# A change to a kernel

A Trainium2 kernel in raw Bass. Each change is traced through the code before it is run; then its result is given, and at the end why.

## The inputs

From the reference program:

~~~python
D_MODEL = 1024
BATCH = 1
SEQ = 1024
DEPTH = 1
CHUNK = 64
MAX_STREAM_CHUNKS = 64
POOL_WINDOWS = (2, 4, 8, 16)
POOL_GROUPS = len(POOL_WINDOWS)
D_POOL = D_MODEL // 2
POOL_GW = D_POOL // POOL_GROUPS
D_CONV = D_MODEL // 2
CONV_WIDTH = 31
N_HEADS = 8
QK_NOPE = 64
QK_ROPE = 32
V_HEAD = 64
Q_LORA = 384
KV_LORA = 256
ROPE_THETA = 10000.0
Q_BLOCK = 128
N_BRANCH = 3
OFF_CONV = D_POOL
OFF_Q = OFF_CONV + 2 * D_CONV
OFF_KV = OFF_Q + Q_LORA
OFF_KR = OFF_KV + KV_LORA
OFF_GATE = OFF_KR + QK_ROPE
D_IN = OFF_GATE + N_BRANCH * D_MODEL
IN_SPLITS = (OFF_CONV, OFF_Q, OFF_KV, OFF_KR, OFF_GATE)
N_EXPERTS = 16
N_GROUPS = 4
EXPERTS_PER_GROUP = N_EXPERTS // N_GROUPS
TOPK_GROUPS = 1
TOP_K = 2
D_EXPERT = 512
MOE_BLOCK = 128
D_PLE = 256
DEEPNORM_ALPHA = (2 * DEPTH) ** 0.25
DEEPNORM_BETA = (8 * DEPTH) ** -0.25
LN_EPS = 1e-5
RMS_EPS = 1e-6
CTX_LEN = 256
GRID_W = 64
ATTN_HEADS = 4
ATTN_HEAD_DIM = 64
ATTN_V_DIM = 2 * ATTN_HEAD_DIM
ATTN_V_W = ATTN_HEADS * ATTN_V_DIM
def setup_inputs(seed=0):
    out = dict(first_inputs(seed))
    for name, value in second_inputs(seed + 1).items():
        if name != "x":
            out[name + "_2"] = value
    return out
def setup_inputs(seed=0):
    import zlib
    import numpy as np
    out = dict(_drawn_inputs(seed))
    spreads = {}
    factors = {'conv_ln_b': 2.713,
     'q_norm_g': 3.519,
     'kv_norm_g': 3.328,
     'norm_post_ffn_2': 4.045,
     'lambda_q2_2': 5.23,
     'lambda_k2_2': 3.92,
     'subln_g_2': 2.773}
    for name, (base, spread) in spreads.items():
        noise = np.random.default_rng([zlib.crc32(name.encode()), seed]).standard_normal(out[name].shape)
        drawn = base * np.exp(spread * noise) if base else spread * noise
        out[name] = jnp.asarray(drawn.astype(out[name].dtype))
    for name, factor in factors.items():
        out[name] = (out[name] * factor).astype(out[name].dtype)
    return out
~~~

## The kernel

This version passes the check below. Parts that the changes do not touch are left out, as marked.

~~~python
from contextlib import ExitStack
import numpy as np
import concourse.bass as bass
from concourse import mybir
F32 = mybir.dt.float32
I32 = mybir.dt.int32
F32R = mybir.dt.float32r
ALU = mybir.AluOpType
ACT = mybir.ActivationFunctionType
AX = mybir.AxisListType.X
P = 128
S = 1024
D = 1024
NT = S // P
ND = D // P
HALF = 512
# ... lines 17 to 19 left out
NH1, NOPE, ROPE, VH = 8, 64, 32, 64
QD = NOPE + ROPE
TAPS = 31
PADZ = 32
PADU = 16
WINDOWS = (2, 4, 8, 16)
NE, NG, EPG = 16, 4, 4
# ... lines 27 to 34 left out
NDN = 4
GATE_W = 3 * ND * P
LAM_INIT = 0.8 - 0.6
BIG = 1e30
COLS = {}
def _columns():
    at = 0
# ... lines 42 to 55 left out
BASE = 2560
UPPER = BASE + 20672
class Chain:
    def __init__(self, eng, sem, start=0):
        self.eng, self.sem, self.start, self.n = eng, sem, start, 0
    def did(self, ins):
        ins.then_inc(self.sem, 1)
        self.n += 1
    def wait(self):
        self.eng.wait_ge(self.sem, self.start + self.n)
    def step(self, ins):
        self.did(ins)
        self.wait()
class Core:
    def __init__(self, nc, ctx, ins, out):
        self.nc, self.ins, self.out = nc, ins, out
        self.regions = {}
        self.loaded = nc.alloc_semaphore("constants_loaded")
# ... lines 74 to 76 left out
        self.ps = ctx.enter_context(nc.psum_tensor("banks", [P, 8, HALF], F32))
    def open_upper(self, ctx, name, dt=F32, first=UPPER, end=ARENA):
        self.regions[first] = end, ctx.enter_context(self.nc.sbuf_tensor(name, [P, end - first], dt))
    def place(self, at, *shape, parts=P, dt=None):
        n = int(np.prod(shape))
        first, end, tensor = 0, UPPER, self.arena
        for x in self.regions:
            if first < x <= at:
                first, (end, tensor) = x, self.regions[x]
        assert at + n <= end, (at, shape)
        v = tensor[0:parts, at - first:at - first + n]
        if dt is not None:
            v = v.bitcast(dt)
        if len(shape) == 2:
            v = v.rearrange("p (a b) -> p a b", a=shape[0])
        elif len(shape) == 3:
            v = v.rearrange("p (a b c) -> p a b c", a=shape[0], b=shape[1])
        return v
    def col(self, name, a=0, b=None):
        at, n = COLS[name]
        return self.arena[:, at + a:at + (n if b is None else b)]
    def semaphore(self, name):
        sem = self.nc.alloc_semaphore(name)
        self.used.append(sem)
        return sem
# ... lines 102 to 129 left out
    got = core.loaded
# ... lines 131 to 152 left out
    for out, turn in ((sin_arg, 0.0), (cos_arg, 0.25)):
        chain.step(v.tensor_scalar(out, ang, float(1 / two_pi), turn, ALU.mult, ALU.add))
        chain.step(v.tensor_scalar(out, out, magic, magic, ALU.add, ALU.subtract))
    for out, turn, tmp in ((sin_arg, 0.0, pos_i.bitcast(F32)), (cos_arg, 0.25, pos_i.bitcast(F32))):
# ... lines 157 to 161 left out
def norm_and_modulation(core, x_at, xhat_dram, hT, at, mod_dram, trig_dram):
    nc, ps = core.nc, core.ps
    sem = lambda n: core.semaphore("n1_" + n)
    loaded = [sem(f"loaded{i}") for i in range(NT)]
    (w_loaded, stats, rstd_done, xhat_done, turned, taken, stored, steps, pool_steps, b_loaded, act_ready,
     done, mod_taken, mod_stored, pos_loaded, trig_args, trig) = map(
# ... lines 168 to 177 left out
    row = core.place(at, HALF)
    bias = core.place(at + HALF, HALF)
# ... lines 180 to 185 left out
    with nc.Block() as block:
# ... lines 187 to 247 left out
        def _(a):
# ... lines 249 to 254 left out
            for b in range(2):
# ... lines 256 to 258 left out
                for k in range(ND):
                    n = ND * b + k
                    a.wait_ge(turned, n + 1)
                    a.activation(hT[:, k, b * HALF:(b + 1) * HALF], ps[:, n % 6, :], ACT.Identity,
                                 bias=core.col("ln_in_b", k, k + 1),
                                 scale=core.col("ln_in_g", k, k + 1)).then_inc(taken, 1)
# ... lines 265 to 271 left out
class Taps:
    def __init__(self, v, core, m, tapped, made=None):
        self.v, self.core, self.z, self.acc, self.tapped = v, core, m["z"], m["acc"], tapped
        self.made = list(made or [0] * 4)
        self.base = list(self.made)
    def one(self, ch):
        v, core, k = self.v, self.core, self.made[ch]
        acc = self.acc[:, ch, :]
        src = self.z[:, ch, k + PADZ - TAPS + 1:k + PADZ - TAPS + 1 + S]
# ... lines 281 to 290 left out
        for _ in range(n):
# ... lines 292 to 299 left out
        for _ in range(SLOT):
# ... lines 301 to 303 left out
def first_projections(core, m):
    nc, ps, hT, u, z, acc, lat = core.nc, core.ps, m["hT"], m["u"], m["z"], m["acc"], m["lat"]
    sem = lambda n: core.semaphore("in_" + n)
    loaded, high_made, low_made, taken = ([sem(f"{n}{i}") for i in range(2)] for n in (
        "w", "high", "low", "taken"))
    done, cleared, h_high, h_low = map(sem, ("done", "cleared", "h_high", "h_low"))
# ... lines 310 to 312 left out
    at = m["split"]
# ... lines 314 to 318 left out
    with nc.Block() as block:
# ... lines 320 to 353 left out
        def _(a):
# ... lines 355 to 375 left out
            def keep(i, dst, first, shift, more):
                for j in range(2):
                    a.wait_ge(done, i * 2 + j + 1)
                    core.waited(a)
                    for c in range(2):
                        at = shift + c * HALF
                        t = a.activation(dst[:, bass.ds(i * 2 + (j - 2 * first), 1), at:at + HALF],
                                         ps[:, 2 * j + c:2 * j + c + 1, :], ACT.Copy)
                    t.then_inc(taken[j], 1)
                    if more:
                        split(i + 1, j)
# ... lines 387 to 392 left out
        def _(v):
            def low(k):
                v.wait_ge(h_high, k + 1)
                v.tensor_tensor(rounded(hl[:, k, :]), hT[:, k, :], plain(hh[:, k, :]),
                                ALU.subtract).then_inc(h_low, 1)
            def split(i, j):
                v.wait_ge(high_made[j], i + 1)
                v.tensor_tensor(rounded(fl(wl[j])), fl(w[j]), plain(fl(wh[j])),
                                ALU.subtract).then_inc(low_made[j], 1)
# ... lines 402 to 424 left out
                for j in range(2):
                    if i + 1 < NPAIR:
                        split(i + 1, j)
                    taps.some(SLOT)
# ... lines 429 to 436 stand in the diff
        sp.dma_start(dst, src[bass.ds(h, 1)].rearrange("a r s -> (a r) s")).then_inc(got, 16)
    sp.dma_start(k[NOPE:QD], m["kr"]).then_inc(got, 16)
KSWAP, UQ, QSWAP, UKV, UV, POOLED, UNITS = 0, 1, 7, 9, 13, 17, 21
def evicted(n):
# ... lines 441 to 445 left out
def heads_and_branches(core, m):
    nc, ps, lat, u, acc, vt = core.nc, core.ps, m["lat"], m["u"], m["acc"], m["vt"]
    sem = lambda n: core.semaphore("hb_" + n)
# ... lines 449 to 451 left out
    (uq_loaded, ukv_loaded, pw_loaded, trig_loaded, rows_stored, squared, geared, summed, rooted, inverted, scaled,
     made, turned, levels, pooled, mixed, added, centred, squared_c, var_summed, var_rooted, var_inverted, normed,
     shaped, pool_steps) = map(sem, (
         "uq_loaded", "ukv_loaded", "pw_loaded", "trig_loaded", "rows_stored", "squared", "geared", "summed",
         "rooted", "inverted", "scaled", "made", "turned", "levels", "pooled", "mixed", "added", "centred",
         "squared_c", "var_summed", "var_rooted", "var_inverted", "normed", "shaped", "pool_steps"))
    at = m["free"]
    def take(*shape, parts=P):
        nonlocal at
        n = int(np.prod(shape))
        at += n
        return core.place(at - n, *shape, parts=parts)
    t1, t2 = take(PADU + S), take(PADU + S)
    wp, ksw = take(4, P), take(S, parts=ROPE)
    qsw = [take(S) for _ in range(2)]
    wuq, wukv = take(3, 6 * P), take(2, 2 * HALF)
    sin_t, cos_t = take(S), take(S)
    st, qraw, more, rs = ([take(S) for _ in range(2)] for _ in range(4))
    sq = [st[0], st[1], qraw[0], more[0], more[1]]
    sqc = [*more, take(S), take(S)]
    halves = lambda t: t.rearrange("p (a b) -> p a b", a=2)
    col = lambda t, c: t[:, c * HALF:(c + 1) * HALF]
    dest = {KSWAP: ksw, UQ + 4: qraw[0], UQ + 5: qraw[1], QSWAP: qsw[0], QSWAP + 1: qsw[1]}
    sent = [*range(UQ, UQ + 4), *range(UKV, UKV + 4)]
    for x, n in enumerate(sent):
        dest[n] = st[x % 2]
    bank = lambda n: 4 + 2 * (n % 2)
    first_taps = taps_made()
    def wait_evicted(eng, n):
        who, count = evicted(n)
        eng.wait_ge(out[who], count)
    with nc.Block() as block:
        @block.sync
        def _(sp):
            sp.dma_start(wuq, core.ins["w_uq_k"]).then_inc(uq_loaded, 16)
            for g in range(P // 16):
                here = slice(16 * g, 16 * g + 16)
                for dst, x in ((sin_t, 1 + g % 2), (cos_t, 0)):
                    sp.dma_start(dst[here].rearrange("f (b n) -> f b n", n=P),
                                 m["trig"][x].rearrange("(b f) n -> f b n", f=16)).then_inc(trig_loaded, 16)
# ... lines 492 to 500 left out
            sp.dma_start(m["kr"], lat[0:ROPE, 5, :]).then_inc(rows_stored, 16)
            store(4)
            store(5)
            for g in range(2):
                sp.wait_ge(turned, g + 2)
                sp.dma_start(m["qr"][g], qraw[g]).then_inc(rows_stored, 16)
            store(6)
            store(7)
            sp.wait_ge(made, POOLED)
            sp.wait_ge(rows_stored, 16 * 3)
# ... lines 511 to 519 stand in the diff
                b = bank(n)
                if n >= 2:
                    wait_evicted(pe, n - 2)
# ... lines 523 to 527 left out
            def sums(b, tiles, ready, first):
                for k, rows in enumerate(tiles):
                    pe.wait_ge(ready, first + k + 1)
                    for c in range(2):
                        t = pe.matmul(ps[:, b + c, :], core.col("ones"), col(rows, c), start=(k == 0),
                                      stop=(k == len(tiles) - 1), skip_group_check=True)
                return t
            unit(KSWAP, 1, lambda k, c: core.col("swap")[0:ROPE, 0:ROPE],
                 lambda k, c: col(lat[0:ROPE, 5, :], c), ROPE)
            sums(0, sq[0:3], squared, 0).then_inc(summed, 1)
            sums(2, sq[3:5], squared, 3).then_inc(summed, 1)
# ... lines 539 to 555 left out
            sums(2, sqc, squared_c, 0).then_inc(var_summed, 1)
# ... lines 557 to 569 left out
        def _(a):
            def evict(n):
                src = ps[:, bank(n):bank(n) + 2, :]
# ... lines 573 to 586 left out
            def root(dst, b, n, eps, done):
                a.activation(halves(dst), ps[:, b:b + 2, :], ACT.Sqrt, bias=core.col(eps),
                             scale=1.0 / n).then_inc(done, 1)
# ... lines 590 to 605 left out
            for k in range(4):
                a.wait_ge(normed, k + 1)
                a.activation(acc[:, k, :], acc[:, k, :], ACT.Silu, bias=core.col("conv_ln_b", k, k + 1),
                             scale=core.col("conv_ln_g", k, k + 1)).then_inc(shaped, 1)
# ... lines 610 to 613 left out
        def _(v):
# ... lines 615 to 626 left out
            def invert(x, ready, count, done):
                v.wait_ge(ready, count)
                v.reciprocal(rs[x], rs[x]).then_inc(done, 1)
# ... lines 630 to 658 left out
            for k in range(4):
                v.wait_ge(centred, k + 1)
                v.tensor_tensor(acc[:, k, :], acc[:, k, :], rs[0], ALU.mult).then_inc(normed, 1)
        @block.gpsimd
        def _(g):
# ... lines 664 to 683 left out
            rope(lat[0:ROPE, 5, :], ksw, ROPE)
            for x in range(2):
                wait_evicted(g, QSWAP + x)
                rope(qraw[x], qsw[x], P)
def latent_attention(core, m):
# ... lines 689 to 720 stand in the diff
                g.tensor_copy(rounded(hh[:, x, :]), hT[:, x, :]).then_inc(h_high, 1)
                g.wait_ge(h_high, x + 1)
                g.tensor_tensor(rounded(hl[:, x, :]), hT[:, x, :], plain(hh[:, x, :]),
# ... lines 724 to 835 stand in the diff
    sem = lambda n: core.semaphore("mg_" + n)
    p_loaded, stored = ([sem(f"{n}{i}") for i in range(2)] for n in ("p", "stored"))
    g_loaded = m["wg_loaded"]
    high_made, low_made, gates_made, gated, made, used, ready, steps = map(sem, (
        "high", "low", "gates_made", "gated", "made", "used", "ready", "steps"))
    GW, PW, NU, NB = GATE_W, 12 * P + 4, 6, 3
    piece = lambda t, b: t[:, b * ND * P:(b + 1) * ND * P]
    hh, hl = m["hh"], m["hl"]
    at = m["split"]
    wh, wl = core.place(at, GW), core.place(at + GW, GW)
    at = m["free"]
# ... lines 847 to 849 left out
    wg = m["wg"]
# ... lines 851 to 853 left out
    with nc.Block() as block:
        @block.sync
        def _(sp):
# ... lines 857 to 863 stand in the diff
            def store(it, j):
# ... lines 865 to 871 stand in the diff
                    load(it + 1, j)
            store(last, 0)
            store(last, 1)
# ... lines 875 to 877 left out
        def _(pe):
            with pe.Fori(0, ND // 2) as it:
                for j in range(2):
                    n0 = it * (2 * NU) + j * NU
                    for n in range(NU):
                        c, b = n // 3, n % 3
                        if c == 0:
                            pe.wait_ge(low_made, it * (2 * NB) + j * NB + b + 1)
# ... lines 886 to 903 left out
        def _(a):
            def split(it, j):
                a.wait_ge(g_loaded[j], it * 16 + 16)
                for b in range(NB):
                    a.activation(rounded(piece(wh, b)), piece(wg[j], b), ACT.Copy).then_inc(high_made, 1)
            split(0, 0)
            def turn(it, j, nxt):
                n0 = it * (2 * NU) + j * NU
                a.wait_ge(p_loaded[j], it * 16 + 16)
                for n in range(NU):
                    b = n % 3
                    a.wait_ge(gates_made, n0 + n + 1)
                    a.wait_ge(used, n0 + n + 9)
                    a.activation(sg[(n + j * NU) % NSG], ps[:, n, :], ACT.Sigmoid,
                                 bias=wp[j][:, 12 * P + b:12 * P + b + 1]).then_inc(gated, 1)
                if nxt:
                    split(*nxt)
# ... lines 921 to 926 left out
        def _(v):
            v.sem_inc(used, 2 * NU)
            def split(it, j):
                for b in range(NB):
                    v.wait_ge(high_made, it * (2 * NB) + j * NB + b + 1)
                    v.tensor_tensor(rounded(piece(wl, b)), piece(wg[j], b), plain(piece(wh, b)),
                                    ALU.subtract).then_inc(low_made, 1)
            split(0, 0)
            def turn(ch, it, j, nxt):
# ... lines 936 to 967 left out
def flat2(ps, b):
    return ps[:, b:b + 2, :].rearrange("p a b -> p (a b)")
def output_and_norm(core, m):
    nc, ps = core.nc, core.ps
    sem = lambda n: core.semaphore("og_" + n)
# ... lines 973 to 979 left out
    at = m["low"]
# ... lines 981 to 985 left out
    at = m["st_at"]
    st, mv, rstd = core.place(at, 12), core.place(at + 12, 2), core.place(at + 16, 1)
    at = m["split"]
# ... lines 989 to 995 left out
    with nc.Block() as block:
# ... lines 997 to 1042 left out
        def _(pe):
# ... lines 1044 to 1056 left out
            def turn(n):
                pe.wait_ge(h_ready, n + 1)
                if n:
                    pe.wait_ge(moved, n)
                for k in range(ND):
                    t = pe.transpose(ps[:, 2 + k // 4, (k % 4) * P:(k % 4 + 1) * P],
                                     b[f"h{n % 2}"][:, k * P:(k + 1) * P], core.col("ident"))
                t.then_inc(turned, 1)
# ... lines 1065 to 1107 left out
        def _(v):
# ... lines 1109 to 1133 left out
            def keep(n):
                v.wait_ge(routed, n + 1)
                v.tensor_copy(m["logits"][:, n * NE:(n + 1) * NE], ps[:, 4, 0:NE]).then_inc(kept, 1)
# ... lines 1137 to 1160 left out
    nc, ps = core.nc, core.ps
    sem = lambda n: core.semaphore("rt_" + n)
# ... lines 1163 to 1166 left out
    at = m["free"]
    def take(*shape):
        nonlocal at
        n = int(np.prod(shape))
        at += n
        return core.place(at - n, *shape)
    aff, sel, tmp, selm, oh1, oh2, pick, rank = (take(NT, NE) for _ in range(8))
    pair, gs = take(NT * NG), take(NT * NG)
    keep, gtmp = take(NT, NG), take(NT, NG)
    peak, wk, off = take(NT), take(NT, 2), take(NT + 1, NE)
    nb, pend, pstart = take(NE), take(NE), take(NE)
# ... lines 1178 to 1180 left out
    place, lane = take(2 * NT), take(P)
    above, in_block, in_row = take(2 * NT, NBLK + 1), take(2 * NT, NBLK), take(2 * NT, P)
    row, bias, both = take(2, HALF), take(2, HALF), take(ND, 2)
# ... lines 1184 to 1310 left out
def grouped_experts(core, m):
    nc, ps = core.nc, core.ps
    sem = lambda n: core.semaphore("e1_" + n)
    NU, NS, W = 4, 6, 2 * D
    loaded = [sem(f"slab{s}") for s in range(NS)]
    high_made = {True: sem("high_up"), False: sem("high_down")}
    low_made = {True: sem("low_up"), False: sem("low_down")}
# ... lines 1318 to 1323 left out
    at = m["low"]
    def take(*shape, dt=None):
        nonlocal at
        n = int(np.prod(shape))
        at += n
        return core.place(at - n, *shape, dt=dt)
# ... lines 1330 to 1333 left out
    at = UPPER
# ... lines 1335 to 1345 left out
            def load(j, up):
                e = sp.value_load(plan[0:1, bass.ds(j, 1)], min_val=0, max_val=NE - 1)
                need = sp.value_load(plan[0:1, bass.ds(j + NBLK, 1)], min_val=0, max_val=1)
                src = core.ins["exp_up_k"] if up else core.ins["exp_down_k"]
                for s in slabs[up]:
                    c = (s - slabs[up][0]) * W
                    sp.wait_ge(low_made[up], count(up, j, s))
                    core.waited(sp)
                    sp.dma_start(raw[s], src[bass.ds(e, 1), :, c:c + W].rearrange("a p n -> (a p) n"),
                                 cond=need, bounds_check="skip_entire_dma").then_inc(loaded[s], 16)
# ... lines 1356 to 1468 left out
            def step(j, more):
                if more:
                    for s in range(NU - 1):
                        split(j + 1, s)
                silu(j)
                if more:
                    move_x(j + 1)
                    split(j + 1, NU - 1)
                move_h(j)
                if not isinstance(j, int) or j:
                    take_y(j - 1)
                for s in range(NU, NS):
                    split(j, s)
# ... lines 1482 to 1507 left out
            def step(j, more):
                if more:
                    for s in range(NU - 1):
                        split(j + 1, s)
                gate(j)
                if more:
                    move_x(j + 1)
                    split(j + 1, NU - 1)
                move_h(j)
                for s in range(NU, NS):
                    split(j, s)
# ... lines 1519 to 1523 left out
    nc, ps, xnT = core.nc, core.ps, m["xnT"]
    sem = lambda n: core.semaphore("ce_" + n)
# ... lines 1526 to 1538 left out
    at = m["free"]
    def take(*shape, dt=None):
        nonlocal at
        n = int(np.prod(shape))
        if at < UPPER < at + n:
            at = UPPER
        at += n
        return core.place(at - n, *shape, dt=dt)
# ... lines 1547 to 1551 left out
    at = early["rest"]
# ... lines 1553 to 1557 left out
    at = UPPER + 2 * D
# ... lines 1559 to 1562 left out
    at = m["split"]
# ... lines 1564 to 1829 left out
def second_projections(core, m):
    nc, ps, xnT = core.nc, core.ps, m["xnT"]
    sem = lambda n: core.semaphore("p2_" + n)
    loaded, taken = ([sem(f"{n}{i}") for i in range(2)] for n in ("w", "taken"))
    (x_high, x_low, high_made, low_made, done, tables, swapped, sined, cosined, added, gated, steps) = map(sem, (
        "x_high", "x_low", "high", "low", "done", "tables", "swapped", "sined", "cosined", "added", "gated", "steps"))
    w = [core.place(m["free"] + i * D, ND, P) for i in range(2)]
    at = m["split"]
# ... lines 1838 to 1841 left out
    q, k, v1, u, gb = (m[n] for n in ("q", "k", "v", "u2", "gb"))
# ... lines 1843 to 1847 left out
    NU, NR, MIXED, V = len(units), 8, 12, 20
    turned = [dst for _, dst, _ in units[:NR]]
# ... lines 1850 to 1902 left out
            def take(n):
                _, dst, width = units[n]
                if dst is None:
                    return
                j = n % 2
                a.wait_ge(done, n + 1)
                if n == V:
                    a.wait_ge(added, NR)
                    a.wait_ge(gated, 4)
                a.activation(dst, ps[:, 3 * j:3 * j + 3, :].rearrange("p a b -> p (a b)")[:, 0:width], ACT.Copy)\
                 .then_inc(taken[j], 1)
# ... lines 1914 to 1967 left out
    nc, ps = core.nc, core.ps
    q, k, v1, vt = (m[n] for n in ("q", "k", "v", "v2"))
    qa, ql, ka, o = m["qa"], m["ql"], m["ka"], m["o2"]
    sem = lambda n: core.semaphore("da_" + n)
    scored, biased, exped, k_high, k_low, q_high, q_low, q_copied = ([sem(f"{n}{i}") for i in range(2)] for n in (
        "scored", "biased", "exped", "k_high", "k_low", "q_high", "q_low", "q_copied"))
    v_turned, v_moved, k_split, q_split = ([sem(f"{n}{h}") for h in range(NH2)] for n in (
        "v_turned", "v_moved", "k_split", "q_split"))
    combined, turned, moved, summed, kept, steps, gained, squared, normed, pool_steps = map(sem, (
        "combined", "turned", "moved", "summed", "kept", "steps", "gained", "squared", "normed", "pool_steps"))
    e, at_ = m["e2"], m["a2"]
    at = m["free_too"]
    def take(*shape):
        nonlocal at
        n = int(np.prod(shape))
        at += n
        return core.place(at - n, *shape)
    G = NH2 * NT
    nb, den, inv, ratio = take(4), take(4), take(4), take(4)
# ... lines 1987 to 1992 left out
    where = lambda g: (g // NT, g % NT)
# ... lines 1994 to 2049 left out
            def sums(g):
                h, _ = where(g)
                pe.wait_ge(moved, 3 * g + 3)
                for t in range(NK2):
                    own = at_[g % 2][t // 8]
                    ins = pe.matmul(ps[:, 7, 0:P], own[:, t % 8, :], vt[t // 8][:, t % 8, h * P:(h + 1) * P],
                                    start=(t == 0), stop=(t == NK2 - 1), skip_group_check=True)
                ins.then_inc(summed, 1)
# ... lines 2058 to 2090 left out
            def bias(g, i):
                x = 2 * (g % 2) + i
                v.wait_ge(scored[i], g + 1)
                v.tensor_reduce(nb[:, x:x + 1], rows[i], AX, ALU.max, negate=True).then_inc(biased[i], 1)
# ... lines 2095 to 2106 left out
            def keep(g):
                h, i = where(g)
                x = 2 * (g % 2)
                v.wait_ge(summed, g + 1)
                v.tensor_scalar(o[:, h, i * P:(i + 1) * P], ps[:, 7, 0:P], inv[:, x:x + 1], None,
                                ALU.mult).then_inc(kept, 1)
# ... lines 2113 to 2134 left out
            def exp(g, i):
                x = 2 * (g % 2) + i
                a.wait_ge(biased[i], g + 1)
                if g >= 2:
                    if i == 0:
                        a.wait_ge(combined, g - 1)
                    else:
                        a.wait_ge(turned, 3 * (g - 1))
                a.activation(e[g % 2][:, i, :], rows[i], ACT.Exp, bias=nb[:, x:x + 1],
                             accum_out=den[:, x:x + 1]).then_inc(exped[i], 1)
            def move(g, r):
                lo, hi = GROUPS[r]
                a.wait_ge(turned, 3 * g + r + 1)
                if g >= 2:
                    a.wait_ge(summed, g - 1)
                a.activation(at_[g % 2][r // 2][:, lo % 8:lo % 8 + hi - lo, :],
                             ps[:, BANK[r], 0:(hi - lo) * P].rearrange("p (a b) -> p a b", b=P), ACT.Copy)\
                 .then_inc(moved, 1)
# ... lines 2153 to 2213 left out
    nc, ps = core.nc, core.ps
    sem = lambda n: core.semaphore("mo_" + n)
# ... lines 2216 to 2219 left out
     turned, moved, routed, kept, steps, pool_steps, ff_cleared) = map(sem, (
         "zeroed", "staged", "made", "squared", "rooted", "taken", "h_ready",
         "h_squared", "h_rooted", "x_ready", "turned", "moved", "routed", "kept", "steps",
         "pool_steps", "ff_cleared"))
    o_turned, o_moved, router_loaded = map(sem, ("o_turned", "o_moved", "router"))
# ... lines 2225 to 2228 left out
    at = m["split"]
    def take(*shape):
        nonlocal at
        n = int(np.prod(shape))
        at += n
        return core.place(at - n, *shape)
# ... lines 2235 to 2239 left out
    at = UPPER
# ... lines 2241 to 2415 left out
    nc, ps = core.nc, core.ps
    sem = lambda n: core.semaphore("ec_" + n)
    centred, exped, ready, turned, steps, chosen, back, kept, flipped = map(sem, (
        "centred", "exped", "ready", "turned", "steps", "chosen", "back", "kept", "flipped"))
    at = m["free"]
    HT, NP = NT // 2, 2 * NE
    def take(n, parts=P, dt=None):
        nonlocal at
        at += n
        return core.place(at - n, n, parts=parts, dt=dt)
# ... lines 2426 to 2485 left out
def chosen_experts(core, m):
    nc, ps = core.nc, core.ps
    sem = lambda n: core.semaphore("e2_" + n)
    raw, loaded = m["ring"], m["ring_loaded"]
    (high_made, low_made, used, gathered, x_turned, x_high, x_low, silu_done, h_ready,
     h_turned, h_high, h_low, y_ready, added, h_loaded) = map(sem, (
         "high", "low", "used", "gathered", "x_turned", "x_high", "x_low", "silu_done",
         "h_ready", "h_turned", "h_high", "h_low", "y_ready", "added", "h_loaded"))
    at = m["free"]
    def take(*shape, dt=None):
        nonlocal at
        n = int(np.prod(shape))
        at += n
        return core.place(at - n, *shape, dt=dt)
    x, sg, h, yo = take(D), take(FE2), take(FE2), take(D)
    at = m["split"]
# ... lines 2502 to 2511 left out
    with nc.Block() as block:
        @block.sync
        def _(sp):
            for n, (kind, e, k) in enumerate(slabs):
                if n < RAW:
                    continue
                src = core.ins["gate_up2"][e * ND + k] if kind == "up" else core.ins["down2"][e * NDN + k]
# ... lines 2519 to 2675 left out
def last_residual(core, m):
    nc = core.nc
    sem = lambda n: core.semaphore("lr_" + n)
    loaded = [sem(f"loaded{i}") for i in range(NT)]
    squared, rooted, ready, stored, pool_steps, scaled = map(sem, (
        "squared", "rooted", "ready", "stored", "pool_steps", "scaled"))
    at = m["free"]
# ... lines 2683 to 2687 left out
    with nc.Block() as block:
# ... lines 2689 to 2697 left out
        def _(a):
            for i in range(NT):
# ... lines 2700 to 2702 left out
                a.activation(sq, ff[i], ACT.Square, accum_out=ss[:, i:i + 1]).then_inc(squared, 1)
# ... lines 2704 to 2717 left out
def build(nc, ins, out):
    with ExitStack() as ctx:
        core = Core(nc, ctx, ins, out)
        small = NCOLS
        def keep(*shape, **kw):
            nonlocal small
            n = int(np.prod(shape))
            small += n
            assert small <= BASE, small
            return core.place(small - n, *shape, **kw)
        def at(x):
            return BASE + x
        def run(stage, *args):
            stage(core, *args)
        dram = core.scratch
        m = {
            "xhat": dram("xhat", [NT, P, D]), "h1": dram("h1", [NT, P, D]),
            "qn": dram("q_nope", [4, P, S]),
            "qr": dram("q_rope", [2, P, S]), "kn": dram("k_nope", [4, P, S]),
            "kr": dram("k_rope", [ROPE, S]), "trig": dram("trig", [3, P, P]), "mod": dram("modulation", [2, 6 * D]),
            "y1": dram("y1", [NBLK, P, D]),
            "h2": dram("h2", [NT, P, D]), "h3": dram("h3", [NT, P, D]), "xn": dram("xn", [NT, P, D]),
            "ff": dram("ff", [NT, P, D]), "merged": dram("merged", [ND, P, S]),
            "logits": keep(P), "weights": keep(2 * NT), "dest": keep(2 * NT, dt=I32),
            "plan": keep(3 * NBLK, dt=I32),
            "slot_token": keep(NBLK, dt=I32), "mod_cols": keep(4 * ND), "tiny": keep(4), "neg_lam": keep(1),
            "logits2": keep(P), "ec_weight": keep(NE), "ec_token": keep(NE, dt=I32),
# ... lines 2745 to 2752 left out
        m["oT"] = core.place(at(12352), 4, S)
        run(load_constants)
        with ExitStack() as own:
            core.open_upper(own, "upper_norm")
            run(norm_and_modulation, at(8192), m["xhat"], m["hT"], UPPER, m["mod"], m["trig"])
        lat_end = at(27008)
        kind = ExitStack()
        core.open_upper(kind, "upper_latent", F32, UPPER, lat_end)
        m["lat"] = core.place(UPPER, 6, S)
        m["w_at"], m["acc_at"] = lat_end, at(16576)
        with ExitStack() as own:
            m["split"] = at(29056)
            core.open_upper(own, "upper_tiles", F32, lat_end, m["split"])
# ... lines 2766 to 2778 stand in the diff
        core.open_upper(kind, "upper_split_h", F32R, lat_end, m["free"])
        m["hh"], m["hl"] = core.place(lat_end, ND, S), core.place(lat_end + ND * S, ND, S)
        m["wg"] = [core.place(at(0) + i * GATE_W, GATE_W) for i in range(2)]
# ... lines 2782 to 2787 stand in the diff
        core.open_upper(kind, "upper_split_gates", F32R, m["split"])
        run(merge, m)
        kind.close()
        core.regions = {}
        kind = ExitStack()
        ada_end = at(29056)
        core.open_upper(kind, "upper_output", F32, UPPER, ada_end)
        m["low"], m["split"], m["wr_at"], m["st_at"] = at(0), ada_end, at(20480), at(28864)
        m["ada"] = [core.place(x, ND, HALF) for x in (at(12288), at(16384), UPPER, at(24768))]
# ... lines 2797 to 2799 left out
        core.regions = {UPPER: core.regions[UPPER]}
# ... lines 2801 to 2806 left out
        core.regions = {}
        m["y_stored"] = core.semaphore("y_stored")
        first = at(15364)
        m["early"] = {
# ... lines 2811 to 2816 left out
            "h_loaded": [core.semaphore(f"early_h{i}") for i in range(2)],
            "p_loaded": [core.semaphore(f"early_p{i}") for i in range(2)],
            "gate_loaded": [core.semaphore(f"early_gate{i}") for i in range(4)],
# ... lines 2820 to 2829 left out
        core.regions = {}
# ... lines 2831 to 2926 left out
def kernel(**inputs):
# ... lines 2928 to 2931 left out
    at = {"pool": 0, "a": 512, "gate": 1024, "cq": 1536, "ckv": 1920, "kr": 2176, "gates": 2208}
# ... lines 2933 to 2949 left out
    row = (axis // 64).astype(np.float32)[:, None] * inv
# ... lines 2951 to 2984 left out
    ins = {k: nc.dram_tensor("in_" + k, v.shape, I32 if v.dtype == np.int32 else F32,
                             kind="ExternalInput").ap() for k, v in arrays.items()}
# ... lines 2987 to 2990 left out
~~~

## The check

Each version is built for the chip and then run in the instruction-level simulator with its race detector on. The run must end, and the outputs must be finite and agree with the reference within bounds. A version can fail by a data race, a semaphore race, a deadlock, NaN or inf, wrong values, a read of memory that it has not written, or a refusal by the build. The simulator fills memory that was never written with NaN and refuses most reads of bytes that still belong to an earlier tile.

## Change 1, to the kernel above

~~~diff
--- before.py
+++ after.py
@@ -429,8 +429,8 @@
             assert taps.made == taps_made(), (taps.made, taps_made())
             for ch in range(4):
                 v.wait_ge(tapped[ch], taps.made[ch])
-def load_heads(sp, m, h, j):
-    q, k, got = m["q1"][j], m["k1"][j], m["q_loaded"][j]
+def load_heads(sp, m, h, x, j):
+    q, k, got = m["q1"][x][j], m["k1"][x][j], m["q_loaded"][x][j]
     for dst, src in ((q[0:NOPE], m["qn"].rearrange("t (h r) s -> (t h) r s", h=2)),
                      (q[NOPE:QD], m["qr"].rearrange("t (h r) s -> (t h) r s", h=4)),
                      (k[0:NOPE], m["kn"].rearrange("t (h r) s -> (t h) r s", h=2))):
@@ -511,9 +511,9 @@
             for q in stored:
                 sp.wait_ge(q, 16 * 4)
             for j in range(2):
-                load_heads(sp, m, j, j)
+                load_heads(sp, m, j, 0, j)
             for j in range(2):
-                sp.wait_ge(m["q_loaded"][j], 16 * 4)
+                sp.wait_ge(m["q_loaded"][0][j], 16 * 4)
         @block.tensor
         def _(pe):
             def unit(n, kk, lhs, rhs, rows=P):
@@ -689,32 +689,29 @@
     nc, ps, vt, oT = core.nc, core.ps, m["vt"], m["oT"]
     sem = lambda n: core.semaphore("at_" + n)
     q_loaded = m["q_loaded"]
-    scored, biased, exped, turned, moved, summed, normed, steps, o_turned, o_moved, h_high, h_low = map(sem, (
-        "scored", "biased", "exped", "turned", "moved", "summed", "normed", "steps", "o_turned",
-        "o_moved", "h_high", "h_low"))
-    q, k = m["q1"], m["k1"]
+    scored, biased, exped, normed, turned, moved, summed, kept, steps, h_high, h_low = map(sem, (
+        "scored", "biased", "exped", "normed", "turned", "moved", "summed", "kept", "steps", "h_high", "h_low"))
     at = UPPER + 4 * S
     e = [core.place(at + i * S, S) for i in range(2)]
     tiny = core.place(at + 2 * S, 16)
-    at = m["free"]
-    pt = [core.place(at + i * S, NT, P) for i in range(2)]
-    o = core.place(at + 2 * S, NT, NH1 * VH)
+    pt = [core.place(m["free"] + i * S, NT, P) for i in range(2)]
     hT, hh, hl = m["hT"], m["hh"], m["hl"]
     mx, nb, den, rec = (tiny[:, 4 * i:4 * i + 4] for i in range(4))
     scale = float(QD) ** -0.5
     N = 2 * NT
+    G = N * NH1 // 2
+    where = lambda g: (g // N, g % N // 2, g % 2)
     with nc.Block() as block:
         @block.sync
         def _(sp):
-            with sp.Fori(1, NH1 // 2) as it:
+            sp.wait_ge(h_low, ND)
+            for it in range(1, NH1 // 2):
+                if it >= 2:
+                    sp.wait_ge(scored, N * (it - 1))
                 for j in range(2):
-                    sp.wait_ge(scored, it * N + (NT * j + NT))
-                    load_heads(sp, m, it * 2 + j, j)
-            sp.wait_ge(h_low, ND)
-            for j in range(2):
-                sp.dma_start(m["wg"][j], core.ins["merge_w"][j][:, 0:GATE_W]).then_inc(m["wg_loaded"][j], 16)
-            for j in range(2):
-                sp.wait_ge(m["wg_loaded"][j], 16)
+                    load_heads(sp, m, 2 * it + j, it % 2, j)
+            sp.dma_start(m["wg"][0], core.ins["merge_w"][0][:, 0:GATE_W]).then_inc(m["wg_loaded"][0], 16)
+            sp.wait_ge(m["wg_loaded"][0], 16)
         @block.gpsimd
         def _(g):
             for x in range(ND):
@@ -724,112 +721,99 @@
                                 ALU.subtract).then_inc(h_low, 1)
         @block.tensor
         def _(pe):
-            pe.sem_inc(scored, N)
-            pe.sem_inc(turned, 2)
-            pe.sem_inc(summed, 2)
-            with pe.Fori(0, NH1 // 2) as it:
-                def scores(n):
-                    i, j = n % NT, n // NT
-                    if i == 0:
-                        pe.wait_ge(q_loaded[j], it * 64 + 64)
-                    pe.wait_ge(exped, it * N + n + 1)
-                    keys = (i + 1) * P
-                    for c in range(0, keys, HALF):
-                        wd = min(HALF, keys - c)
-                        t = pe.matmul(ps[:, 2 * (n % 2) + c // HALF, 0:wd], q[j][:, i * P:(i + 1) * P],
-                                      k[j][:, c:c + wd], start=True, stop=True)
-                    t.then_inc(scored, 1)
-                def turn(n):
-                    i = n % NT
-                    pe.wait_ge(exped, it * N + n + 3)
-                    pe.wait_ge(moved, it * N + n)
-                    for t in range(i + 1):
-                        ins = pe.transpose(ps[:, 4 + t // 4, (t % 4) * P:(t % 4 + 1) * P],
-                                           e[n % 2][:, t * P:(t + 1) * P], core.col("ident"))
-                    ins.then_inc(turned, 1)
-                def sums(n):
-                    i, j = n % NT, n // NT
-                    pe.wait_ge(moved, it * N + n + 1)
-                    pe.wait_ge(normed, it * N + n + 3)
-                    for t in range(i + 1):
-                        ins = pe.matmul(ps[:, 6 + n % 2, 0:VH], pt[n % 2][:, t, :],
-                                        vt[:, t, bass.ds(it * (2 * VH) + j * VH, VH)],
-                                        start=(t == 0), stop=(t == i))
-                    ins.then_inc(summed, 1)
-                scores(0)
-                scores(1)
-                for n in range(N):
-                    turn(n)
-                    if n + 2 < N:
-                        scores(n + 2)
-                    if n:
-                        sums(n - 1)
-                sums(N - 1)
-            for i in range(NT):
-                pe.wait_ge(normed, NH1 * NT + 4)
-                if i >= 2:
-                    pe.wait_ge(o_moved, i - 1)
-                for t in range(4):
-                    ins = pe.transpose(ps[:, i % 2, t * P:(t + 1) * P], o[:, i, t * P:(t + 1) * P],
-                                       core.col("ident"))
-                ins.then_inc(o_turned, 1)
+            def scores(g):
+                it, i, j = where(g)
+                x = it % 2
+                if i == 0:
+                    pe.wait_ge(q_loaded[x][j], 64 * (it // 2 + 1))
+                if g >= 2:
+                    pe.wait_ge(exped, g - 1)
+                keys = (i + 1) * P
+                for c in range(0, keys, HALF):
+                    wd = min(HALF, keys - c)
+                    t = pe.matmul(ps[:, 2 * j + c // HALF, 0:wd], m["q1"][x][j][:, i * P:(i + 1) * P],
+                                  m["k1"][x][j][:, c:c + wd], start=True, stop=True)
+                t.then_inc(scored, 1)
+            def turn(g):
+                _, i, j = where(g)
+                pe.wait_ge(normed, g + 1)
+                if g:
+                    pe.wait_ge(moved, g)
+                for t in range(i + 1):
+                    ins = pe.transpose(ps[:, 4 + t // 4, (t % 4) * P:(t % 4 + 1) * P],
+                                       e[j][:, t * P:(t + 1) * P], core.col("ident"))
+                ins.then_inc(turned, 1)
+            def sums(x):
+                it, i, _ = where(2 * x)
+                pe.wait_ge(moved, 2 * x + 2)
+                if x >= 2:
+                    pe.wait_ge(kept, x - 1)
+                for t in range(i + 1):
+                    for j in range(2):
+                        h = 2 * it + j
+                        ins = pe.matmul(ps[64 * j:64 * j + 64, 6 + x % 2, 0:P], vt[:, t, h * VH:(h + 1) * VH],
+                                        pt[j][:, t, :], start=(t == 0), stop=(t == i), skip_group_check=True)
+                ins.then_inc(summed, 1)
+            scores(0)
+            scores(1)
+            for g in range(G):
+                turn(g)
+                if g + 2 < G:
+                    scores(g + 2)
+                if g % 2:
+                    sums(g // 2)
         @block.vector
         def _(v):
-            v.sem_inc(normed, 4)
-            per = 3 * N
-            with v.Fori(0, NH1 // 2) as it:
-                c = Chain(v, steps, it * per)
-                def bias(n):
-                    i = n % NT
-                    v.wait_ge(scored, it * N + n + 1 + N)
-                    row = ps[:, 2 * (n % 2):2 * (n % 2) + 2, :].rearrange("p a b -> p (a b)")
-                    c.step(v.memset(row[0:64, i * P + 64:(i + 1) * P], -BIG))
-                    c.step(v.reduce_max(mx[:, n % 2:n % 2 + 1], row[:, 0:(i + 1) * P], AX))
-                    v.tensor_scalar(nb[:, n % 2:n % 2 + 1], mx[:, n % 2:n % 2 + 1], -scale, None,
-                                    ALU.mult).then_inc(biased, 1)
-                def normalise(n):
-                    i, j, x = n % NT, n // NT, n % 4
-                    v.wait_ge(summed, it * N + n + 3)
-                    c.step(v.reciprocal(rec[:, x:x + 1], den[:, x:x + 1]))
-                    v.tensor_scalar(o[:, i, bass.ds(it * (2 * VH) + j * VH, VH)],
-                                    ps[:, 6 + n % 2, 0:VH], rec[:, x:x + 1], None,
-                                    ALU.mult).then_inc(normed, 1)
-                bias(0)
-                bias(1)
-                for n in range(N):
-                    if n + 2 < N:
-                        bias(n + 2)
-                    if n:
-                        normalise(n - 1)
-                normalise(N - 1)
-                assert c.n == per
-            for i in range(NT):
-                v.wait_ge(o_turned, i + 1)
-                v.tensor_copy(oT[:, :, i * P:(i + 1) * P],
-                              ps[:, i % 2, :].rearrange("p (a b) -> p a b", a=4)).then_inc(o_moved, 1)
+            c = Chain(v, steps)
+            def bias(g):
+                _, i, j = where(g)
+                v.wait_ge(scored, g + 1)
+                row = flat2(ps, 2 * j)
+                c.step(v.memset(row[0:64, i * P + 64:(i + 1) * P], -BIG))
+                c.step(v.reduce_max(mx[:, j:j + 1], row[:, 0:(i + 1) * P], AX))
+                v.tensor_scalar(nb[:, j:j + 1], mx[:, j:j + 1], -scale, None, ALU.mult).then_inc(biased, 1)
+            def normalise(g):
+                _, i, j = where(g)
+                v.wait_ge(exped, g + 1)
+                c.step(v.reciprocal(rec[:, j:j + 1], den[:, j:j + 1]))
+                row = e[j][:, 0:(i + 1) * P]
+                v.tensor_scalar(row, row, rec[:, j:j + 1], None, ALU.mult).then_inc(normed, 1)
+            def keep(x):
+                it, i, _ = where(2 * x)
+                v.wait_ge(summed, x + 1)
+                v.tensor_copy(oT[:, it, i * P:(i + 1) * P], ps[:, 6 + x % 2, 0:P]).then_inc(kept, 1)
+            bias(0)
+            bias(1)
+            normalise(0)
+            for g in range(G):
+                if g + 1 < G:
+                    normalise(g + 1)
+                if g + 2 < G:
+                    bias(g + 2)
+                if g % 2 == 0 and g:
+                    keep(g // 2 - 1)
+            keep(G // 2 - 1)
         @block.scalar
         def _(a):
-            a.sem_inc(exped, 2)
-            with a.Fori(0, NH1 // 2) as it:
-                def exp(n):
-                    i = n % NT
-                    a.wait_ge(biased, it * N + n + 1)
-                    a.wait_ge(turned, it * N + n + 1)
-                    a.wait_ge(normed, it * N + n + 1)
-                    row = ps[:, 2 * (n % 2):2 * (n % 2) + 2, :].rearrange("p a b -> p (a b)")
-                    a.activation(e[n % 2][:, 0:(i + 1) * P], row[:, 0:(i + 1) * P], ACT.Exp,
-                                 bias=nb[:, n % 2:n % 2 + 1], scale=scale,
-                                 accum_out=den[:, n % 4:n % 4 + 1]).then_inc(exped, 1)
-                exp(0)
-                for n in range(N):
-                    i = n % NT
-                    if n + 1 < N:
-                        exp(n + 1)
-                    a.wait_ge(turned, it * N + n + 3)
-                    a.wait_ge(summed, it * N + n + 1)
-                    src = ps[:, 4:6, :].rearrange("p a b -> p (a b)")
-                    a.activation(pt[n % 2].rearrange("p a b -> p (a b)")[:, 0:(i + 1) * P],
-                                 src[:, 0:(i + 1) * P], ACT.Copy).then_inc(moved, 1)
+            def exp(g):
+                _, i, j = where(g)
+                a.wait_ge(biased, g + 1)
+                if g >= 2:
+                    a.wait_ge(turned, g - 1)
+                a.activation(e[j][:, 0:(i + 1) * P], flat2(ps, 2 * j)[:, 0:(i + 1) * P], ACT.Exp,
+                             bias=nb[:, j:j + 1], scale=scale, accum_out=den[:, j:j + 1]).then_inc(exped, 1)
+            def move(g):
+                _, i, j = where(g)
+                a.wait_ge(turned, g + 1)
+                if g >= 2:
+                    a.wait_ge(summed, g // 2)
+                a.activation(pt[j].rearrange("p a b -> p (a b)")[:, 0:(i + 1) * P], flat2(ps, 4)[:, 0:(i + 1) * P],
+                             ACT.Copy).then_inc(moved, 1)
+            exp(0)
+            for g in range(G):
+                if g + 1 < G:
+                    exp(g + 1)
+                move(g)
 def merge(core, m):
     nc, ps = core.nc, core.ps
     branch = (m["poolT"], m["acc"], m["oT"])
@@ -857,7 +841,8 @@
             def load(it, j, gates=True):
                 t = it * 2 + j
                 if gates:
-                    sp.wait_ge(low_made, t * NB - NB)
+                    if not isinstance(it, int):
+                        sp.wait_ge(low_made, t * NB - NB)
                     sp.dma_start(wg[j], core.ins["merge_w"][t][:, 0:GW]).then_inc(g_loaded[j], 16)
                 sp.wait_ge(used, it * (2 * NU) + j * NU + 1)
                 sp.dma_start(wp[j], core.ins["merge_w"][t][:, GW:GW + PW]).then_inc(p_loaded[j], 16)
@@ -865,7 +850,7 @@
                 sp.wait_ge(ready, it * 4 + 2 * j + 2)
                 sp.dma_start(m["merged"][it * 2 + j], out[j]).then_inc(stored[j], 16)
             load(0, 0, False)
-            load(0, 1, False)
+            load(0, 1)
             with sp.Fori(0, last) as it:
                 for j in range(2):
                     store(it, j)
@@ -2766,13 +2751,14 @@
             core.open_upper(own, "upper_split_in", F32R, m["split"])
             run(first_projections, m)
         core.regions = {UPPER: core.regions[UPPER]}
-        m["vt"] = core.place(at(12352), NT, HALF)
-        m["q1"] = [core.place(UPPER + i * 2 * S, S, parts=QD) for i in range(2)]
-        m["k1"] = [core.place(UPPER + i * 2 * S + S, S, parts=QD) for i in range(2)]
-        m["q_loaded"] = [core.semaphore(f"heads_q{i}") for i in range(2)]
+        sets = [UPPER, at(4096)]
+        m["q1"] = [[core.place(x + i * 2 * S, S, parts=QD) for i in range(2)] for x in sets]
+        m["k1"] = [[core.place(x + i * 2 * S + S, S, parts=QD) for i in range(2)] for x in sets]
+        m["q_loaded"] = [[core.semaphore(f"heads_q{x}{i}") for i in range(2)] for x in range(2)]
         with ExitStack() as own:
             core.open_upper(own, "upper_heads", F32, lat_end)
             m["free"] = lat_end
+            m["vt"] = core.place(at(45440), NT, HALF)
             run(heads_and_branches, m)
         core.regions = {UPPER: core.regions[UPPER]}
         m["free"] = at(43392)
@@ -2782,6 +2768,7 @@
         m["wg_loaded"] = [core.semaphore(f"gates_w{i}") for i in range(2)]
         with ExitStack() as own:
             core.open_upper(own, "upper_attention", F32, m["free"])
+            m["vt"] = core.place(at(45440), NT, HALF)
             run(latent_attention, m)
         del core.regions[m["free"]]
         m["hT_at"], m["free"], m["split"] = at(0), UPPER, m["free"]
~~~

### Trace

1. Hunks in order.
 - `load_heads` gains a set index `x`; `q1`, `k1`, `q_loaded` become `[x][j]`.
 - `heads_and_branches` preloads set 0.
 - `latent_attention` is rewritten: Python loops, heads paired by `where(g)`, probabilities normalised before the transpose, `oT` written directly. PSUM banks 0-3 hold scores, 4-5 transposes, 6-7 sums. `o`, `o_turned`, `o_moved` go, and `kept` is new.
 - `merge` now loads `wg[1]` itself.
 - `build` places set 1 at `at(4096)` and moves `vt` from `at(12352)` to `at(45440)`, once in "upper_heads" and again in "upper_attention".

2. Head loads. Set 1 covers at(4096)..at(8192), and `wg[0]` covers at(0)..at(3072). Could a load overwrite `hT` while GpSimd still splits it? `sp.wait_ge(h_low, ND)` comes first, and `h_low` reaches 8 only after all eight subtractions, so whatever part of `hT` lies there is finished. For it=1, set 1 receives 4*16=64. For it=2, set 0 waits `scored` 16, which means all scores of it=0 are complete. For it=3, set 1 waits `scored` 32. PE waits `64 * (it // 2 + 1)`: 64, 64, 128, 128. Each reload of a set comes after the scores that waited for its previous 64, so increments of two loads do not mix. Closed by `sp.wait_ge(scored, N * (it - 1))`.

3. Score banks. `scores(g)` writes banks 2j and 2j+1 after `exped >= g-1`, so exp(g-2), the last reader, is complete. `bias(g)` waits `scored` g+1 and `exp(g)` waits `biased` g+1. For g=63: i=7, keys=1024, two 512-column matmuls, within the bank limit. `nb[j]` is rewritten in bias(g) after scores(g), which already followed exp(g-2). Closed.

4. `e`, `den`, `rec`. Could exp(g) overwrite `e[j]` under turn(g-2)? It waits `turned >= g-1`, exactly the completion of turn(g-2). That turn followed `normed >= g-1`, so normalise(g-2) has finished with `den` and `rec`. The reciprocal is followed by `c.step`'s wait before its use as a scalar operand, which the Trainium skill requires on VectorE. Closed.

5. Transposes and sums. turn(g) waits `normed` g+1 and `moved` g, so banks 4-5 are drained. move(g) waits `summed >= g//2`, so sums(g//2-1) has left `pt[j]`. sums(x) waits `moved` 2x+2 and `kept` x-1, so keep(x-2) has left bank 6+x%2.
 Do the two interleaved accumulation groups clear each other? Head j=0 writes partitions 0-63 and j=1 writes 64-127. The Trainium skill's PSUM page says that a first matmul clears the bits of its bank and the quadrants it writes, so quadrants 0-1 and 2-3 are independent. M=64 at output partition 64 with K=128 is a column-tile position. The result is [64 value columns, 128 queries], which fits `oT[:, it, ...]` with partition 64j+d. Closed.

6. Progress of attention.
 - PE: scores0, scores1, turn0, scores2, turn1, scores3, sums0, turn2, scores4.
 - Vector: bias0, bias1, norm0, norm1, bias2, norm2, bias3, norm3, bias4, keep0.
 - Scalar: exp0, exp1, move0, exp2, move1, exp3.
 exp2 needs bias2, which needs scores2, which needs turn0, which needs norm0. sums0 needs move1, after exp2. turn2 needs norm2 and move1; exp3 needs bias3 and turn1. Middle trip g=4: norm5 needs exp5, exp5 needs turn3; bias6 needs scores6 after turn4; keep1 needs sums1, issued before turn4. At the end, g=62 does norm63 and keep30, then keep31 waits `summed` 32. No cycle.

7. Merge. `load(0, 1)` skips the `low_made` wait because `it` is an int, loads `wg[1]` and gives `g_loaded[1]` 16, which `split(0,1)` awaits. `used` starts at 12 against a need of 7. The old k/q set 1 is dead after the attention block. In the loop `it + 1` is a register expression, so its wait stays. Closed.

8. New `vt` during `heads_and_branches`. `vt` takes 8*512=4096 words from at(45440). `m["free"] = lat_end` is at(27008), so `vt` occupies offsets 18432..22528 from lat_end. Does `take` stay below 18432? Summing the printed takes:
 - t1, t2: 0..2080; wp: ..2592; ksw: ..3616; qsw: ..5664
 - wuq: ..7968; wukv: ..10016; sin_t, cos_t: ..12064
 - st: ..14112; qraw: ..16160; more: ..18208
 - rs[0]: 18208..19232; rs[1]: 19232..20256
 - sqc[2]: 20256..21280; sqc[3]: 21280..22304
 So `vt` shares bytes with most of `rs[0]`, all of `rs[1]`, `sqc[2]` and `sqc[3]`, on the same partitions. The former `vt` at at(12352) was outside this area.

9. Are the lifetimes disjoint? `vt` must survive from the eviction of units UV (13..16) to attention's last sums. Scratch use: `root` writes an `rs` tile, `v.reciprocal(rs[x], rs[x])` rewrites it, `sums(2, sqc, squared_c, 0)` reads all four `sqc` tiles, and Vector ends with `v.tensor_tensor(acc[:, k, :], acc[:, k, :], rs[0], ALU.mult)`. The `sqc` tiles and, in its last use, `rs[0]` serve the convolution norm and are live late in the block.
 If the V units are evicted before the norm's scratch is written, the squares and roots land on `vt`. If they are evicted around it, they land on `rs[0]`, which Vector reads in its last loop.
 Harmless order would need every eviction of V that touches `rs[0]` after `normed`, and of the rest after the variance sums.

10. What orders them? PE's `wait_evicted(pe, n - 2)` orders an eviction only against the unit two later; evictions of UV+2 and UV+3 are awaited only by POOLED units. Those two write vt rows t=4..7, offsets 20480..22528, on `sqc[2]` and `sqc[3]`. The printed waits of the norm (such as `centred` and `normed`) name no V eviction. Before the change no such wait was needed, since the buffers were disjoint, and this hunk adds none.
 The eviction lines and the writer of `sqc` are left out, so which engine meets which first is not shown. Evictions go to more than one engine through `out[who]`, while Vector reads `rs[0]`.

11. Second placement of `vt`. In "upper_attention" at(45440) follows `pt` (at(43392)..at(45440)) and ends at(49536), exactly where the former `o` ended, so space holds. The bytes are those "upper_heads" wrote, read through another tensor name; nothing printed between touches them. Whether the simulator objects to the new owner is not shown, and it would come later than step 9's conflict.

12. Weighing. Attention itself closes in steps 2 to 6. The serious fault is `vt` laid over live `rs` and `sqc` scratch with no added wait. The forecast is an unordered access pair on those bytes inside `heads_and_branches`. If hidden waits happen to serialise them, destroyed values or squares would give wrong numbers instead; a pass needs an accidental safe order.

Verdict before the run: it fails with a data race (chance of passing: 17 in 100).

### Result

The version failed with a data race.

~~~text
RaceCondition: Single-core race (core 0)
WRITE(upper_heads) without proper synchronization with prior op READ(upper_heads) which is DVE instruction #236, but this WRITE is only synchronized with DVE instructions through #233.
Prior Instruction I-1500 : DVE TensorTensor wait:S[hb_centred]>=4 out=[dt.float32@arena_set+22208:[[23232, 128], [1, 1024]]] in=[dt.float32@arena_set+22208:[[23232, 128], [1, 1024]], dt.float32@upper_heads_set+18208:[[22528, 128], [1, 1024]]] op=AluOpType.mult  update:S[hb_normed]++1
Current Instruction I-1418 : ACT Activation wait:S[hb_made]>=14 out=[dt.float32@upper_heads_set+18432:[[22528, 128], [1, 1024]]] in=[dt.float32@banks_set+3072:[[4096, 128], [1, 1024]], 0, 1, 0] func=ActivationFunctionType.Copy  update:S[hb_out_act]++1
~~~

## Trying a fix

Steps 8 to 10 found it: `hb_out_act`'s eviction writes `vt` at 18432, inside `rs[0]` (18208), which the `hb_normed` multiply reads. `vt` needs at(12352) in this block, yet `keep` fills `oT` there during attention, so it must then be copied to at(45440).

~~~diff
--- before.py
+++ after.py
@@ -690,6 +690,7 @@
     sem = lambda n: core.semaphore("at_" + n)
     q_loaded = m["q_loaded"]
-    scored, biased, exped, normed, turned, moved, summed, kept, steps, h_high, h_low = map(sem, (
-        "scored", "biased", "exped", "normed", "turned", "moved", "summed", "kept", "steps", "h_high", "h_low"))
+    scored, biased, exped, normed, turned, moved, summed, kept, steps, h_high, h_low, vt_moved = map(sem, (
+        "scored", "biased", "exped", "normed", "turned", "moved", "summed", "kept", "steps", "h_high", "h_low",
+        "vt_moved"))
     at = UPPER + 4 * S
     e = [core.place(at + i * S, S) for i in range(2)]
@@ -705,4 +706,5 @@
         @block.sync
         def _(sp):
+            sp.dma_start(vt, m["vt_from"]).then_inc(vt_moved, 16)
             sp.wait_ge(h_low, ND)
             for it in range(1, NH1 // 2):
@@ -746,4 +748,6 @@
             def sums(x):
                 it, i, _ = where(2 * x)
+                if x == 0:
+                    pe.wait_ge(vt_moved, 16)
                 pe.wait_ge(moved, 2 * x + 2)
                 if x >= 2:
@@ -2759,5 +2763,5 @@
             core.open_upper(own, "upper_heads", F32, lat_end)
             m["free"] = lat_end
-            m["vt"] = core.place(at(45440), NT, HALF)
+            m["vt"] = core.place(at(12352), NT, HALF)
             run(heads_and_branches, m)
         core.regions = {UPPER: core.regions[UPPER]}
@@ -2769,5 +2773,5 @@
         with ExitStack() as own:
             core.open_upper(own, "upper_attention", F32, m["free"])
-            m["vt"] = core.place(at(45440), NT, HALF)
+            m["vt_from"], m["vt"] = m["vt"], core.place(at(45440), NT, HALF)
             run(latent_attention, m)
         del core.regions[m["free"]]
~~~

The heads block gets its old disjoint `vt` back. The copy fills at(45440)..at(49536), beside `pt`. `sums(0)` waits for all 16 increments, and `keep(0)` waits for `summed`, so no `oT` write can precede the copy's reads. The attention block holds twelve semaphores of its own, as before the change. The remaining risk is a second fault in the rewritten attention or the early gate loads that the first race hid; their printed waits close. Chance of passing: 80 in 100.

The patched version passed the check.

The run confirms that the patched version passes, though it was not run on a chip. It cures the fault: `vt` lies outside the heads scratch while evictions fill it. The patch gives up the single home of `vt`, adding one copy and one semaphore; no hunk was tested alone. "`vt` needs at(12352)" is too strong: scratch kept below offset 18432 would also leave at(45440) free. Part of the heads block is left out, so that `at(12352)` is free there rests on the version before the change, which passed with `vt` in that place.

## Why change 1 failed

The rule comes from the message: a write must be synchronised with the earlier reads of its bytes. Before the change no wait between the evictions and this scratch was needed, because `vt` at at(12352) lay outside the scratch that `take` hands out; `oT` took those bytes only after the last sums.

A chip would be exposed too: the Trainium skill calls unsynchronised concurrent access a real hazard, and an early eviction replaces `rs[0]` values still to be multiplied.

The trace in hindsight. The forecast was right. Step 8 decided it: its sums recount correctly, and the message confirms both placements. Step 9 named the very read, and step 10 the missing order.

Step 10 rested on left-out eviction lines; the message settles that ACT evicts unit 13 and that this write is unordered with the DVE read. The overlap with `rs[1]` and `sqc` in steps 8 to 10 is real by arithmetic, but the message names no such pair. The patched version has none of these overlaps, since `vt` is outside the scratch while that block runs. Step 11's doubt about reading `vt` under a new tensor name is not settled: the patched version copies the values into at(45440) through the new tensor itself.

To carry over. When a long-lived buffer moves to a fixed address inside a region that a stage also fills with bump-allocated scratch, add up every scratch tile to its end. For each overlap, find what orders the last use of whichever comes first, buffer or scratch, before the first write of the other. A buffer that must outlive the stage has to come after the scratch.
